# A change to a kernel

A Trainium2 kernel in raw Bass. Each change is traced through the code before it is run; then its result is given, and at the end why.

## The inputs

From the reference program:

~~~python
D_MODEL = 1024
BATCH = 1
SEQ = 128
DEPTH = 2
DEC_BATCH = 1
DEC_SEQ = 512
PAST_LEN = 128
GRID_W = 64
N_EVEN = (DEPTH + 1) // 2
N_ODD = DEPTH // 2
HA_HEADS = 4
HA_DK = 128
HA_DV = 128
HA_W = HA_HEADS * HA_DK
CHUNK = 32
MLA_HEADS = 8
MLA_DN = 64
MLA_DR = 32
MLA_DV = 64
MLA_Q_RANK = 384
MLA_KV_RANK = 256
ROPE_BASE = 10000.0
Q_BLOCK = 128
AB_IN = 5 * HA_W + MLA_Q_RANK + MLA_KV_RANK + MLA_DR
AB_OUT = HA_HEADS * HA_DV + MLA_HEADS * MLA_DV
AB_SPLITS = (HA_W, 2 * HA_W, 3 * HA_W, 4 * HA_W, 5 * HA_W, 5 * HA_W + MLA_Q_RANK, 5 * HA_W + MLA_Q_RANK + MLA_KV_RANK)
SC_W = 512
SC_K = 3
CF_W = 512
CF_K = 31
CD_IN = 3 * SC_W + 2 * CF_W
CD_OUT = SC_W + CF_W
CD_SPLITS = (SC_W, 2 * SC_W, 3 * SC_W, 3 * SC_W + CF_W)
N_GROUPS = 4
EXP_PER_GROUP = 8
N_EXPERTS = N_GROUPS * EXP_PER_GROUP
EXP_FF = 128
TOP_K = 2
ALPHA = (2.0 * DEPTH) ** 0.25
BETA = (8.0 * DEPTH) ** -0.25
LN_EPS = 1e-5
RMS_EPS = 1e-6
F32 = jnp.float32
~~~

The reference program's inputs, by name, type and shape:

~~~text
x_prompt: float32 [1, 128, 1024]
x_sample: float32 [1, 512, 1024]
state_hgrn_fwd: float32 [1, 1, 4, 128, 128]
state_hgrn_bwd: float32 [1, 1, 4, 128, 128]
cache_mla_ckv: float32 [1, 1, 128, 256]
cache_mla_krope: float32 [1, 1, 128, 32]
c: float32 [1, 1024]
c_ctx: float32 [1024]
mod_w: float32 [2, 1024, 6144]
mod_b: float32 [2, 6144]
ln_g: float32 [2, 2, 1024]
ln_b: float32 [2, 2, 1024]
ab_w_in: float32 [1, 1024, 3232]
ab_w_out: float32 [1, 1024, 1024]
hgrn_lb_logits: float32 [2, 2, 512]
hgrn_norm_g: float32 [1, 128]
mla_q_norm_g: float32 [1, 384]
mla_w_uq: float32 [1, 384, 768]
mla_kv_norm_g: float32 [1, 256]
mla_w_ukv: float32 [1, 256, 1024]
cd_w_in: float32 [1, 1024, 2560]
cd_w_out: float32 [1, 1024, 1024]
sc_conv_w: float32 [1, 3, 512]
cf_conv_w: float32 [1, 31, 512]
cf_conv_b: float32 [1, 512]
cf_ln_g: float32 [1, 512]
cf_ln_b: float32 [1, 512]
moe_w_group: float32 [2, 1024, 4]
moe_w_expert: float32 [2, 1024, 32]
moe_w_gate: float32 [2, 32, 1024, 128]
moe_w_up: float32 [2, 32, 1024, 128]
moe_w_down: float32 [2, 32, 128, 1024]
~~~

## The kernel

This version passes the check below. Parts that the changes do not touch are left out, as marked.

~~~python
import concourse.bass as bass
from concourse import mybir
from contextlib import ExitStack
import numpy as np
D = 1024
KD = D // 128
NT = 5
NLAT = 512
NTOK = 640
CH = 32
HA, DK = 4, 128
MH, DN, DR, DV = 8, 64, 32, 64
QR, KVR = 384, 256
AB_IN = 5 * 512 + QR + KVR + DR
NE, NG, EG, FF = 32, 4, 8, 128
# ... lines 16 to 23 left out
NEXTRA = 10
# ... lines 25 to 67 left out
FIRST_MODS = [("mod", 0), ("mod", 1), ("modb", 0), ("mod", 2), ("modb", 1), ("mod", 3), ("modb", 2), ("modb", 3)]
ATTN_MOD_TILE = 3
UNIT_MODS = [[("mod", 1, 3 * u), ("mod", 1, 3 * u + 1)] for u in range(4)]
STEP_MODS = {(u, 2): [("mod", 1, 3 * u + 2)] for u in range(4)}
STEP_MODS[0, 0] = [("modb", 1, 0), ("modb", 1, 1)]
STEP_MODS[0, 3] = [("modb", 1, 2)]
# ... lines 74 to 85 stand in the diff
            g += [("v", t) for t in range(6)]
            g += [("k", 0), ("q", 0), ("qP", 0)]
            steps = [(h, t) for h in range(MH) for t in range(NT)]
# ... lines 89 to 110 left out
            g += [("oaT", j) for j in range(4)]
        else:
# ... lines 113 to 121 stand in the diff
    ALU = mybir.AluOpType
    ACT = mybir.ActivationFunctionType
# ... lines 124 to 126 left out
    with ctx:
        def sb(name, shape, dt=f32):
            return ctx.enter_context(nc.sbuf_tensor(name, shape, dt))
        def sem(name):
            return ctx.enter_context(nc.semaphore(name))
        C = sb("consts", [128, NCONST])
        X = sb("x_tm", [128, NT, D])
        HT = sb("h_cm", [128, KD, NTOK])
        OT = sb("mix_cm", [128, KD, NTOK])
        W = sb("weights", [128, 3 * 4096])
        GR = sb("gate_rows", [128, 2048])
        LNR = sb("ln_rows", [128, 2, 1024])
        Z = sb("scratch", [128, 15360])
        MB2 = sb("mod_bias2", [2, 512])
        MR = sb("mod_row", [2, 2, 512])
        MC = sb("mod_cols", [128, 2, 2, KD, 2])
        CT = sb("c_cm", [128, 16])
        VC = sb("vectors_cm", [128, 43])
# ... lines 145 to 154 left out
        ZERO = sb("zero_state", [128, 128])
        HSS = sb("head_square_sums", [128, 20])
# ... lines 157 to 162 stand in the diff
        W12 = sb("pair_weights", [128, 2, NT])
        RUN = sb("running_count", [128, NE])
# ... lines 165 to 170 left out
        RI = sb("extra_pairs", [128, 1], i32)
        IXG = sb("gather_now", [128, 2], i32)
        IXY = sb("scatter_now", [128, 2], i32)
        PS = ctx.enter_context(nc.psum_tensor("ps", [128, 4, 1024], f32))
# ... lines 175 to 177 left out
        ident = const("ident")
# ... lines 179 to 182 left out
        slot_full = [sem(f"slot_full{i}") for i in range(4)]
        slot_free = [sem(f"slot_free{i}") for i in range(4)]
        w_full = [sem(f"w_full{i}") for i in range(3)]
        vec_step, act_step, pool_step = sem("vec_step"), sem("act_step"), sem("pool_step")
        d_const, d_vec, d_x, d_rows = sem("d_const"), sem("d_vec"), sem("d_x"), sem("d_rows")
        d_cache, d_kv_out, d_xr = sem("d_cache"), sem("d_kv_out"), sem("d_xr")
        c_silu, lb_exp_in, lb_exp = sem("c_silu"), sem("lb_exp_in"), sem("lb_exp")
        sq_ready, rms_in, rms_sd, norm_ready = sem("sq_ready"), sem("rms_in"), sem("rms_sd"), sem("norm_ready")
        kr_ready, q_raw, q_rot = sem("kr_ready"), sem("q_raw"), sem("q_rot")
        max_ready, exp_ready = sem("max_ready"), sem("exp_ready")
        h_zero, h_f, h_l, h_arg, h_exp, h_mul = (sem("h_zero"), sem("h_f"), sem("h_l"), sem("h_arg"),
                                                 sem("h_exp"), sem("h_mul"))
        h_vm, h_s0, d_state = sem("h_vm"), sem("h_s0"), sem("d_state")
        o_var, o_sd, o_ready = sem("o_var"), sem("o_sd"), sem("o_ready")
        ln_var, ln_sd, x_ready, h_ready = sem("ln_var"), sem("ln_sd"), sem("x_ready"), sem("h_ready")
        d_ln = sem("d_ln")
        d_mr, d_g1, d_r = [sem(f"d_mr{i}") for i in range(2)], sem("d_g1"), sem("d_r")
        tap_diag = sem("tap_diag")
        const_ready = sem("const_ready")
        d_hst = [sem(f"d_hst{i}") for i in range(2)]
        d_wr = sem("d_wr")
# ... lines 204 to 210 stand in the diff
        cd_out_v = sem("cd_out_v")
        d_out = sem("d_out")
        def moe_sems(l):
            names = ["w0", "w1", "w2", "w3", "xw0", "xw1", "g0", "g1", "t", "xa", "xv", "gu", "sg", "hid", "ht", "hidt",
                     "down", "ya", "yv", "s0", "s1", "s_ix", "pool_passed"]
            return {n: sem(f"moe{l}_{n}") for n in names}
        MS = [moe_sems(l) for l in range(2)]
        def ps(*name):
            return PS[:, GROUP[name] % 4, :]
        def open_group(pe, *name):
            n = GROUP[name]
            if n >= 4:
                pe.wait_ge(slot_free[n % 4], n // 4)
        def close_group(ins, *name):
            ins.then_inc(slot_full[GROUP[name] % 4], 1)
        def filled(eng, *name):
            eng.wait_ge(slot_full[GROUP[name] % 4], GROUP[name] // 4 + 1)
        def release(ins, *name):
            ins.then_inc(slot_free[GROUP[name] % 4], 1)
        def emptied(eng, *name):
            eng.wait_ge(slot_free[GROUP[name] % 4], GROUP[name] // 4 + 1)
# ... lines 232 to 249 left out
        OTF = OT[:, :, :].rearrange("p a b -> p (a b)")
# ... lines 251 to 271 left out
        ZT = z(6144, 2048).rearrange("p (b d) -> p b d", b=2)
        HB = z(8192, 2048).rearrange("p (b d) -> p b d", b=2)
# ... lines 274 to 285 left out
        LG = OTF[:, 0:180].rearrange("p (t c) -> p t c", t=NT)
        RT = OTF[:, 4096:5056].rearrange("p (a c) -> p a c", a=6)
        YB = OTF[:, 0:4096].rearrange("p (b k d) -> p b k d", b=2, k=2)
# ... lines 289 to 368 left out
        def _(sp):
# ... lines 370 to 404 left out
            for l in range(2):
# ... lines 406 to 409 left out
                for n in range(lo, hi):
                    load_item(n)
                    if n == 2:
                        sp.dma_start(X[:, 0:4, :], xs).then_inc(d_x, 16)
                        sp.dma_start(X[:, 4, :], A["x_prompt"][0]).then_inc(d_x, 16)
# ... lines 415 to 440 left out
                pairs = sp.value_load(RI[0:1, 0:1], min_val=0, max_val=NEXTRA // 2)
                with sp.If(pairs > 0):
                    with sp.Fori(0, pairs) as j:
                        for u in range(2):
                            e = sp.value_load(EXI[0:1, bass.ds(j * 2 + u, 1)], min_val=0, max_val=NE - 1)
                            sp.wait_ge(m["down"], NE + j * 2 + (u - 1))
                            load_expert(l, e, u, m[f"xw{u}"])
            for t in range(NT):
                sp.wait_ge(x_ready, 15 + t + 1)
                dst = O["y_sample"][0, t * 128:(t + 1) * 128, :] if t < 4 else O["y_prompt"][0]
                sp.dma_start(dst, X[:, t, :]).then_inc(d_out, 16)
            sp.wait_ge(d_out, 16 * NT)
        @block.gpsimd
        def _(pool):
            steps = [0]
            def chain(ins):
                steps[0] += 1
                ins.then_inc(pool_step, 1)
                pool.wait_ge(pool_step, steps[0])
# ... lines 460 to 501 left out
            pool.dma_start(X[:, 0:4, :], A["x_sample"][0].rearrange("(t p) d -> p t d", p=128)).then_inc(d_xr, 16)
            pool.dma_start(X[:, 4, :], A["x_prompt"][0]).then_inc(d_xr, 16)
            for l in range(2):
                m = MS[l]
                if l == 1:
                    pool.wait_ge(x_ready, 10)
                    for i in range(4 * PE_TAPS):
                        j, k = i // PE_TAPS, CFK - PE_TAPS + i % PE_TAPS
                        nc.gpsimd.tensor_scalar(DG[i], ident, CW[:, 4 * k + j:4 * k + j + 1], None, ALU.mult).then_inc(tap_diag, 1)
                pool.wait_ge(const_ready, 1)
                pool.dma_start(TBL.rearrange("(p a) c -> p (a c)", p=128), NOR[:, :]).then_inc(d_init, 16)
                for k in range(2):
                    if k == 0:
                        if l == 0:
                            filled(pool, "oaT", 3)
                        else:
                            pool.wait_ge(x_ready, 10)
                        pool.dma_start(LNR[:, 0, :], A["ln_g"][l, 0].partition_broadcast(128)).then_inc(d_ln, 16)
                        pool.dma_start(LNR[:, 1, :], A["ln_b"][l, 0].partition_broadcast(128)).then_inc(d_ln, 16)
                        pool.dma_start(WR[:, :, 0:4], A["moe_w_group"][l].rearrange("(k p) n -> p k n", p=128)).then_inc(d_wr, 16)
                        pool.dma_start(WR[:, :, 4:36], A["moe_w_expert"][l].rearrange("(k p) n -> p k n", p=128)).then_inc(d_wr, 16)
                        for t in range(NT):
                            pool.wait_ge(h_ready, 5 * l + t + 1)
                            pool.dma_start(HD[t * 128:(t + 1) * 128, :], HB[:, t % 2, :]).then_inc(d_hst[t % 2], 16)
                        pool.wait_ge(x_ready, 10 * l + 5)
                        pool.dma_start(LNR[:, 0, :], A["ln_g"][l, 1].partition_broadcast(128)).then_inc(m["s0"], 16)
                        pool.dma_start(LNR[:, 1, :], A["ln_b"][l, 1].partition_broadcast(128)).then_inc(m["s1"], 16)
# ... lines 529 to 551 left out
                def tiles(n0, h0, count):
                    for u in range(count):
# ... lines 554 to 563 left out
                        nc.gpsimd.indirect_dma_start(
                            out=YD[:, :], out_offset=bass.IndirectOffsetOnAxis(ap=IXY[:, par:par + 1], axis=0),
                            in_=ZT[:, par, :], in_offset=None,
                            bounds_check=2 * NTOK - 1, oob_is_err=False).then_inc(m[f"s{par}"], 16)
                emptied(pool, "tb", l)
# ... lines 569 to 573 left out
                pairs = pool.value_load(RI[0:1, 0:1], min_val=0, max_val=NEXTRA // 2)
                with pool.If(pairs > 0):
                    with pool.Fori(0, pairs) as j:
                        tiles(j * 2 + NE, j * 16 + 8 * NE, 2)
                pool.wait_ge(m["s0"], pairs * 16 + (16 + 8 * NE))
                pool.wait_ge(m["s1"], pairs * 16 + (16 + 8 * NE))
# ... lines 580 to 591 stand in the diff
        def _(act):
            steps = [0]
            def chain(ins):
                steps[0] += 1
# ... lines 596 to 602 stand in the diff
                for k in range(0, KD, 2):
                    filled(act, "xT", l, k)
                    A_(HT[:, k, 0:512], ps("xT", l, k)[:, 0:512], ACT.Identity,
                       bias=shift[:, k, 0:1], scale=scale[:, k, 0:1])
                    release(A_(HT[:, k, 512:640], ps("xT", l, k)[:, 512:640], ACT.Identity,
                               bias=shift[:, k, 1:2], scale=scale[:, k, 1:2]), "xT", l, k)
            act.wait_ge(d_vec, 16 * 9)
# ... lines 610 to 616 stand in the diff
            for t in range(NT):
                emptied(act, "cq", t)
                A_(z(6816 + 640 * t, QR), CQ[:, t, 0:QR], ACT.Square, accum_out=SS[:, t, 0:1])
# ... lines 620 to 622 left out
            for r in range(2):
                filled(act, "ckvT", r)
                release(A_(CKVT[:, r, :], ps("ckvT", r)[:, 0:768], ACT.Copy), "ckvT", r)
            for t in range(6):
                filled(act, "v", t)
                release(A_(VT[:, t, :], ps("v", t)[:, 0:512], ACT.Copy), "v", t)
            def kq_evac(h):
                b = h % 2
                filled(act, "k", h)
                release(A_(KT[0:64, b, :], ps("k", h)[0:64, 0:768], ACT.Copy), "k", h)
                filled(act, "q", h)
                ins = A_(QT[0:96, b, :], ps("q", h)[0:96, 0:640], ACT.Copy)
# ... lines 635 to 665 left out
            for u in range(4):
# ... lines 667 to 674 left out
                A_(KHAT[:, :, :], mid[:, :, :], ACT.Exp, scale=-1.0).then_inc(h_exp, 1)
# ... lines 676 to 679 left out
                for n in range(NT):
# ... lines 681 to 685 left out
                    release(A_(KTT[:, i % 2, :], ps("hk", u, n)[:, 0:256], ACT.Copy), "hk", u, n)
                    if d == 0 and n >= 1:
                        tt = n - 1
                        filled(act, "ho", u, tt)
                        release(A_(HO[:, tt, 256 * hp:256 * hp + 256], ps("ho", u, tt)[:, 0:256], ACT.Copy), "ho", u, tt)
                if d == 0:
                    filled(act, "ho", u, 4)
                    release(A_(HO[:, 4, 256 * hp:256 * hp + 256], ps("ho", u, 4)[:, 0:256], ACT.Copy), "ho", u, 4)
# ... lines 694 to 696 left out
            for j in range(4):
                filled(act, "oaT", j)
                release(A_(OT[:, j, :], ps("oaT", j)[:, 0:640], ACT.Copy), "oaT", j)
            def ln_sqrt(q):
                act.wait_ge(ln_var, q + 1)
                A_(RSD[:, q % 2, 0:1], RSD[:, q % 2, 0:1], ACT.Sqrt).then_inc(ln_sd, 1)
# ... lines 703 to 709 stand in the diff
                        for j in range(4):
                            filled(act, "cd", c, j)
# ... lines 712 to 714 left out
                            elif c == 2:
                                release(A_(SQ[:, j, 0:640], src[:, 0:640], f), "cd", c, j)
                            elif c == 4:
# ... lines 718 to 727 left out
                    for j in range(4):
                        act.wait_ge(cd_u, j + 1)
                        A_(OT[:, 4 + j, 0:512], CO[:, j, 0:512], ACT.Silu, bias=VC[:, 27 + j:28 + j], scale=VC[:, 23 + j:24 + j])
                        A_(OT[:, 4 + j, 512:640], CO[:, j, 527:655], ACT.Silu, bias=VC[:, 27 + j:28 + j],
                           scale=VC[:, 23 + j:24 + j]).then_inc(cd_out, 1)
                for t in range(NT + 2):
                    if t < NT:
                        ln_sqrt(10 * l + t)
# ... lines 736 to 740 left out
                               ps("hT", l, t).rearrange("p (k c) -> p k c", k=8), ACT.Copy), "hT", l, t)
# ... lines 742 to 745 left out
                def tiles(n0, h0, count):
                    def out_half(u):
                        act.wait_ge(m["down"], n0 + (u + 1))
                        act.wait_ge(m[f"s{u % 2}"], 16 + h0 + 16 * (u // 2))
                        A_(ZT[:, u % 2, 0:512], bank(6), ACT.Copy).then_inc(m["ya"], 1)
                    for u in range(count):
# ... lines 752 to 754 left out
                        A_(XGT[:, u % 2, 0:512], bank(0), ACT.Copy).then_inc(m["xa"], 1)
# ... lines 756 to 760 left out
                emptied(act, "tb", l)
# ... lines 762 to 765 left out
                act.wait_ge(rt_ready, l + 1)
                pairs = act.value_load(RI[0:1, 0:1], min_val=0, max_val=NEXTRA // 2)
# ... lines 768 to 775 stand in the diff
            V = nc.vector
            def chain(ins):
                steps[0] += 1
                ins.then_inc(vec_step, 1)
                dve.wait_ge(vec_step, steps[0])
            def mod_row(l, c):
# ... lines 782 to 784 left out
                if l or c >= 2:
                    pl, pc = divmod(12 * l + c - 2, 12)
                    if pc < 4:
                        filled(dve, "modb", pl, pc)
# ... lines 789 to 792 left out
            def mod_columns(l, c):
                filled(dve, "modb", l, c)
                i, half = c // 2, c % 2
                src = ps("modb", l, c)[:, 0:8].rearrange("p (k g) -> p k g", g=2)
# ... lines 797 to 803 stand in the diff
                    filled(dve, "xT", l, k)
                    for g, (a, b) in enumerate(((0, 512), (512, 640))):
                        ins = V.tensor_scalar(HT[:, k, a:b], ps("xT", l, k)[:, a:b], MC[:, l, 1, k, g:g + 1],
                                              MC[:, l, 0, k, g:g + 1], ALU.mult, ALU.add)
                    release(ins, "xT", l, k)
# ... lines 809 to 818 left out
            chain(V.reciprocal(LBS[:, 2, :], LBS[:, 2, :]))
# ... lines 820 to 825 left out
                        ins = V.tensor_scalar(PAY[:, k, t, c:c + 1], const("pidx"), 128.0 * t + k * c * NTOK, None, ALU.add)
            chain(ins)
# ... lines 828 to 834 stand in the diff
            dve.wait_ge(rms_sd, 1)
            chain(V.reciprocal(RR[:, :, :], RR[:, :, :]))
# ... lines 837 to 980 left out
            chain(V.tensor_reduce(HSS[:, :], SQB.rearrange("p (g v) -> p g v", v=128), AX.X, ALU.add))
# ... lines 982 to 986 left out
            chain(V.reciprocal(HSS[:, :], HSS[:, :]))
            chain(V.tensor_tensor(HO3, HO3, HSS[:, :].unsqueeze(2).to_broadcast([128, 20, 128]), ALU.mult))
            V.tensor_tensor(HOF, HOF, HGF, ALU.mult).then_inc(o_ready, 1)
            def ln_first(q):
                b = q % 2
                for s in range(2):
                    V.bn_stats(ST6[:, b, s, :], ZT[:, b, s * 512:s * 512 + 512]).then_inc(vec_step, 1)
                    steps[0] += 1
# ... lines 995 to 1007 stand in the diff
            def first_max(src, n, prio, out, tmp, mx):
                chain(V.tensor_reduce(mx, src, AX.X, ALU.max))
# ... lines 1010 to 1012 left out
                chain(V.tensor_reduce(tmp, out, AX.X, ALU.max))
                chain(V.tensor_tensor(out, out, tmp.unsqueeze(2).to_broadcast([128, NT, n]), ALU.is_equal))
            def gated_convolutions():
# ... lines 1016 to 1048 left out
                V.tensor_tensor(OT[:, 0:4, :], OT[:, 0:4, :], BG[:, :, :], ALU.mult).then_inc(cd_out_v, 1)
# ... lines 1050 to 1067 left out
                chain(V.reciprocal(RST, RST))
                for j in range(4):
                    V.tensor_tensor(CO[:, j, :], CO[:, j, :], RST, ALU.mult).then_inc(cd_u, 1)
# ... lines 1071 to 1079 stand in the diff
                dve.wait_ge(d_g1, 16 * (l + 1))
                def mod_for_experts(t):
                    b, g = t % 2, (0 if t < 4 else 1)
                    if t == 0:
                        dve.wait_ge(d_r, 48 * (l + 1))
                    if t >= 2:
                        filled(dve, "hT", l, t - 2)
# ... lines 1087 to 1092 stand in the diff
                    filled(dve, "y", l, t)
                    release(V.tensor_tensor(ZT[:, b, :], ps("y", l, t), G1[:, g, :], ALU.mult), "y", l, t)
                    emptied(dve, "y", l, t)
                    chain(V.scalar_tensor_tensor(out=ZT[:, b, :], in0=X[:, t, :], scalar=ALPHA, in1=ZT[:, b, :],
# ... lines 1097 to 1109 stand in the diff
                D4 = RT[:, 0, 0:20].rearrange("p (t g) -> p t g", t=NT)
                V.tensor_tensor(D4, gl, gm.unsqueeze(2).to_broadcast([128, NT, 4]), ALU.subtract).then_inc(rt_exp_in, 1)
# ... lines 1112 to 1115 left out
                chain(V.tensor_reduce(EI, RT[:, 1, :].rearrange("p (t g e) -> p t e g", t=NT, g=4), AX.X, ALU.add))
# ... lines 1117 to 1124 left out
                chain(V.tensor_reduce(sume, D4, AX.X, ALU.add))
                chain(V.tensor_scalar(pg, ex, 1.0, None, ALU.add))
                chain(V.tensor_tensor(pg, pg, sume, ALU.mult))
                chain(V.reciprocal(W12[:, 0, :], pg))
                chain(V.tensor_tensor(W12[:, 1, :], W12[:, 0, :], ex, ALU.mult))
# ... lines 1130 to 1137 left out
                    chain(V.tensor_tensor(CM[:, t, :], ps("ct", l)[:, t * 32:t * 32 + 32], RUN[:, :], ALU.add))
                    ins = V.tensor_tensor(RUN[:, :], ps("ct", l)[:, 512 + t * 32:512 + t * 32 + 32], RUN[:, :], ALU.add)
# ... lines 1140 to 1180 left out
                chain(V.tensor_copy(TI[:, :], ps("tb", l)[:, 0:NTILE]))
                release(V.tensor_copy(TY[:, :], ps("tb", l)[:, NTILE:2 * NTILE]), "tb", l)
                def tiles(n0, h0, count):
# ... lines 1184 to 1186 left out
                    def out_half(u):
                        dve.wait_ge(m["down"], n0 + (u + 1))
                        dve.wait_ge(m[f"s{u % 2}"], 16 + h0 + 16 * (u // 2))
                        V.tensor_copy(ZT[:, u % 2, 512:1024], bank(7)).then_inc(m["yv"], 1)
# ... lines 1191 to 1206 left out
                pairs = dve.value_load(RI[0:1, 0:1], min_val=0, max_val=NEXTRA // 2)
                with dve.Fori(0, NI) as i:
                    tiles(i * U, i * (8 * U), U)
                with dve.If(pairs > 0):
# ... lines 1211 to 1232 stand in the diff
            def mod_product(l, c, lo=0, hi=KD):
                if lo == 0:
                    weights(pe, "mod", l, c)
                    open_group(pe, "mod", l, c)
                w = slot3(WITEM[("mod", l, c)]["slot"]).rearrange("p (k n) -> p k n", k=8)
                for k in range(lo, hi):
                    ins = T.matmul(ps("mod", l, c)[0:2, 0:512], CT[:, :].rearrange("p (g k) -> p k g", g=2)[:, k, :],
                                   w[:, k, :], start=(k == 0), stop=(k == KD - 1))
                if hi == KD:
                    close_group(ins, "mod", l, c)
            def mod_turn(l, c):
                emptied(pe, "mod", l, c)
                open_group(pe, "modb", l, c)
                for b in range(4):
                    ins = T.matmul(ps("modb", l, c)[:, 2 * b:2 * b + 2], MR[:, c % 2, b * 128:b * 128 + 128],
                                   C[0:2, 0:2], start=True, stop=True)
# ... lines 1249 to 1262 stand in the diff
                    for k in range(KD):
                        ins = T.matmul(ps(*name)[:, a:b], w[:, k, col:col + 128], HT[:, k, a:b],
                                       start=(k == 0), stop=(k == KD - 1))
                close_group(ins, *name)
            def project_tm(name, src, t, parts):
                open_group(pe, *name)
                for at, w in parts:
                    for k in range(KD):
                        ins = T.matmul(ps(*name)[:, at:at + w.shape[2]], src[:, k, t * 128:t * 128 + 128], w[:, k, :],
                                       start=(k == 0), stop=(k == KD - 1))
                close_group(ins, *name)
# ... lines 1274 to 1279 left out
            T.matmul(v[:, 0:16], V1[:, :], C[0:16, 0:16], start=True, stop=True)
            T.matmul(v[:, 16:59], V2[:, :], C[0:43, 0:43], start=True, stop=True)
            close_group(T.matmul(v[:, 64:188], V3[:, :], C[0:124, 0:124], start=True, stop=True), "vec")
            emptied(pe, "vec")
# ... lines 1284 to 1290 stand in the diff
            pe.wait_ge(norm_ready, NT)
            pe.wait_ge(d_cache, 32)
            for r in range(3):
                open_group(pe, "cqT", r)
                for t in range(NT):
                    ins = T.transpose(ps("cqT", r)[:, t * 128:t * 128 + 128], CQ[:, t, r * 128:r * 128 + 128], ident)
                close_group(ins, "cqT", r)
            for r in range(2):
                open_group(pe, "ckvT", r)
                srcs = [CQ[:, t, QR + r * 128:QR + r * 128 + 128] for t in range(4)]
                srcs += [CC[:, r * 128:r * 128 + 128], CQ[:, 4, QR + r * 128:QR + r * 128 + 128]]
                for t, src in enumerate(srcs):
                    ins = T.transpose(ps("ckvT", r)[:, t * 128:t * 128 + 128], src, ident)
                close_group(ins, "ckvT", r)
            open_group(pe, "krT")
            srcs = [CQ[:, t, 640:672] for t in range(4)] + [CC[:, KVR:288], CQ[:, 4, 640:672]]
            for t, src in enumerate(srcs):
                ins = T.matmul(ps("krT")[64:96, t * 128:t * 128 + 128], src, ident, start=True, stop=True)
            close_group(ins, "krT")
            perm = const("perm", slice(64, 96))
            emptied(pe, "krT")
            open_group(pe, "krP")
            close_group(T.matmul(ps("krP")[64:96, 0:512], perm, KRS[64:96, :], start=True, stop=True), "krP")
# ... lines 1314 to 1398 left out
            for u in range(4):
# ... lines 1400 to 1425 left out
                for n in range(NT):
# ... lines 1427 to 1431 left out
                    open_group(pe, "ho", u, n)
                    for hh in range(2):
                        h = 2 * hp + hh
                        T.matmul(ps("ho", u, n)[:, hh * 128:hh * 128 + 128], SC[:, d, i % 2, hh, :],
                                 HV[:, t, h * 128:h * 128 + 128], start=True, stop=False, skip_group_check=True)
                        for step in range(4):
                            j = step if d == 0 else 3 - step
                            ins = T.matmul(ps("ho", u, n)[32 * j:32 * j + 32, hh * 128:hh * 128 + 128],
                                           QTIL[:, hh, t * 128 + 32 * j:t * 128 + 32 * j + 32], state_before(i, n, step, hh),
                                           start=False, stop=(step == 3), skip_group_check=True)
                    close_group(ins, "ho", u, n)
# ... lines 1443 to 1445 left out
            for j in range(4):
                open_group(pe, "oaT", j)
                for t in range(NT):
                    ins = T.transpose(ps("oaT", j)[:, t * 128:t * 128 + 128], HO[:, t, j * 128:j * 128 + 128], ident)
                close_group(ins, "oaT", j)
# ... lines 1451 to 1458 stand in the diff
                            project_cm(("cd", c, j), w, j * 128)
                    pe.wait_ge(cd_up, 1)
                    for j in range(4):
                        pe.wait_ge(tap_diag, PE_TAPS * (j + 1))
                        open_group(pe, "cv", j)
                        for i in range(PE_TAPS):
                            k = CFK - PE_TAPS + i
                            for at, a, n in ((0, 0, 512), (512, 527, 128)):
                                ins = T.matmul(ps("cv", j)[:, at:at + n], DG[PE_TAPS * j + i], UP[:, j, a + k:a + k + n],
                                               start=(i == 0), stop=(i == PE_TAPS - 1))
                        close_group(ins, "cv", j)
                    emptied(pe, "cv", 3)
                    for name, src in (("mean", CO), ("var", SQ)):
                        pe.wait_ge(cd_conv if name == "mean" else cd_sq, 4 if name == "mean" else 1)
                        open_group(pe, name)
                        for b in range(2):
                            for j in range(4):
                                ins = T.matmul(ps(name)[:, b * 512:b * 512 + 328], const("ones"), src[:, j, b * 328:b * 328 + 328],
                                               start=(j == 0), stop=(j == 3))
                        close_group(ins, name)
                if l == 0:
                    for j in range(4):
                        emptied(pe, "oaT", j)
                else:
# ... lines 1483 to 1504 stand in the diff
                close_group(T.matmul(ps("ct", l)[:, 512:672], const("ones"), RT[:, 5, :], start=True, stop=True), "ct", l)
                pe.wait_ge(d_tb, 16 * (l + 1))
                open_group(pe, "tb", l)
                for c in range(2):
                    ins = T.matmul(ps("tb", l)[:, NTILE * c:NTILE * (c + 1)], TBR.rearrange("n (s c) -> n c s", c=2)[:, c, :],
# ... lines 1510 to 1516 stand in the diff
                    def transposes(u):
                        pe.wait_ge(m[f"g{u % 2}"], h0 + 16 * (u // 2 + 1))
                        pe.wait_ge(m["xa"], 1 + n0 + u)
                        pe.wait_ge(m["xv"], 1 + n0 + u)
                        for k in range(KD):
                            ins = T.transpose(bank(k // 4)[:, (k % 4) * 128:(k % 4) * 128 + 128],
                                              XG[:, u % 2, k * 128:k * 128 + 128], ident)
                        ins.then_inc(m["t"], 1)
                    def gate_up(u):
# ... lines 1526 to 1531 left out
                        for k in range(KD):
                            ins = T.matmul(bank(2 + u % 2)[:, 0:256], XGT[:, u % 2, k * 128:k * 128 + 128], w[:, k, :],
                                           start=(k == 0), stop=(k == KD - 1))
                        ins.then_inc(m["gu"], 1)
                    def down(u):
                        pe.wait_ge(m["hid"], n0 + (u + 1))
                        T.transpose(bank(4 + u % 2)[:, 0:128], HID[:, u % 2, :], ident).then_inc(m["ht"], 1)
# ... lines 1539 to 1553 left out
                pairs = pe.value_load(RI[0:1, 0:1], min_val=0, max_val=NEXTRA // 2)
                with pe.Fori(0, NI) as i:
                    tiles(i * U, i * (8 * U), U, lambda u: pe.wait_ge(m[f"w{u % 4}"], i * 96 + 48 * (u // 4 + 1)))
                with pe.If(pairs > 0):
                    with pe.Fori(0, pairs) as j:
                        tiles(j * 2 + NE, j * 16 + 8 * NE, 2, lambda u: pe.wait_ge(m[f"xw{u}"], j * 48 + 48))
# ... lines 1560 to 1582 left out
~~~

## The check

Each version is built for the chip and then run in the instruction-level simulator with its race detector on. The run must end, and the outputs must be finite and agree with the reference within bounds. A version can fail by a data race, a semaphore race, a deadlock, NaN or inf, wrong values, a read of memory that it has not written, or a refusal by the build. The simulator fills memory that was never written with NaN and refuses most reads of bytes that still belong to an earlier tile.

## Change 1, to the kernel above

~~~diff
--- before.py
+++ after.py
@@ -74,12 +74,14 @@
 STEP_MODS[1, 0] = [("modb", 1, 3)]
 CD_ORDER = (3, 4, 0, 1, 2)
 PE_TAPS = 7
+OUT_ORDER = [("y", 0), ("y", 1), ("y", 2), ("hT", 0), ("y", 3), ("hT", 1), ("lg", 0), ("y", 4), ("hT", 2), ("lg", 1),
+             ("hT", 3), ("lg", 2), ("hT", 4), ("lg", 3), ("lg", 4)]
 def psum_groups():
     g = [("vec",)]
     for l in range(2):
         if l == 0:
             g += [(kind, 0, c) for kind, c in FIRST_MODS]
-        g += [("xT", l, k) for k in range(KD)]
+        g += [("xT", l, k) for k in range(KD if l == 0 else NT)]
         if l == 0:
             g += [("cq", t) for t in range(NT)]
             g += [("cqT", r) for r in range(3)] + [("ckvT", r) for r in range(2)] + [("krT",), ("krP",)]
@@ -113,9 +115,8 @@
             g += [("cd", c, j) for c in CD_ORDER for j in range(4)]
             g += [("cv", j) for j in range(4)]
             g += [("mean",), ("var",)]
-        g += [("y", l, t) for t in range(NT)]
-        g += [("hT", l, t) for t in range(NT)]
-        g += [("lg", l), ("ct", l), ("tb", l)]
+        g += [(kind, l, t) for kind, t in OUT_ORDER]
+        g += [("ct", l), ("tb", l)]
     return {name: n for n, name in enumerate(g)}
 def build(nc, A, O):
     f32, i32, bf16 = mybir.dt.float32, mybir.dt.int32, mybir.dt.bfloat16
@@ -157,6 +158,7 @@
         ST6 = sb("ln_stats", [128, 2, 2, 6])
         MV = sb("ln_mean_var", [128, 2, 2])
         RSD = sb("ln_rstd", [128, 2, 2])
+        NB = sb("ln_shift", [128, 2])
         WR = sb("router_w", [128, KD, 36])
         RS = sb("router_small", [128, 10, 8])
         O4 = sb("group_onehot", [128, NT, 4])
@@ -204,7 +206,8 @@
         rt_slots, d_init, d_scat, d_tb = sem("rt_slots"), sem("d_init"), sem("d_scat"), sem("d_tb")
         rt_exp_in, rt_exp, rt_mask, rt_ready = sem("rt_exp_in"), sem("rt_exp"), sem("rt_mask"), sem("rt_ready")
         d_yl = [sem(f"d_yl{i}") for i in range(2)]
-        y_used = sem("y_used")
+        y_used, y_scaled = sem("y_used"), sem("y_scaled")
+        ln_shift, ln_normed = sem("ln_shift_ready"), sem("ln_normed")
         moe_done = sem("moe_done")
         cd_pad, cd_conv, cd_sq, cd_sd, cd_u = (sem("cd_pad"), sem("cd_conv"), sem("cd_sq"), sem("cd_sd"), sem("cd_u"))
         cd_out, cd_up = sem("cd_out_a"), sem("cd_up")
@@ -580,12 +583,22 @@
                 pool.wait_ge(m["g0"], pairs * 16 + (16 + 8 * NE))
                 pool.wait_ge(m["g1"], pairs * 16 + (16 + 8 * NE))
                 pool.sem_inc(moe_done, 1)
+                def affine(t):
+                    b = (10 * l + 5 + t) % 2
+                    pool.wait_ge(m["s0"], pairs * 16 + (16 + 8 * NE))
+                    pool.wait_ge(ln_normed, 5 * l + t + 1)
+                    chain(nc.gpsimd.tensor_tensor(ZT[:, b, :], ZT[:, b, :], LNR[:, 0, :], ALU.mult))
+                    nc.gpsimd.tensor_tensor(X[:, t, :], ZT[:, b, :], LNR[:, 1, :], ALU.add).then_inc(x_ready, 1)
                 for t in range(NT):
                     if t >= 2:
                         pool.wait_ge(y_used, 5 * l + t - 1)
                     for k in range(2):
                         pool.dma_start(YB[:, t % 2, k, :],
                                        YD[k * NTOK + t * 128:k * NTOK + (t + 1) * 128, :]).then_inc(d_yl[t % 2], 16)
+                    if t >= 2:
+                        affine(t - 2)
+                affine(3)
+                affine(4)
             pool.wait_ge(d_kv_out, 32)
             pool.wait_ge(d_state, 64)
         @block.scalar
@@ -596,7 +609,8 @@
                 ins.then_inc(act_step, 1)
                 act.wait_ge(act_step, steps[0])
             A_ = nc.scalar.activation
-            def h_evac(l):
+            def h_evac0():
+                l = 0
                 for c in range(4):
                     emptied(act, "modb", l, c)
                 shift, scale = MC[:, l, 0], MC[:, l, 1]
@@ -610,7 +624,14 @@
             A_(V1[:, :], V1[:, :], ACT.Silu).then_inc(c_silu, 1)
             act.wait_ge(lb_exp_in, 1)
             A_(LBS[:, 0:2, :], LBS[:, 0:2, :], ACT.Exp).then_inc(lb_exp, 1)
-            h_evac(0)
+            def h_evac1(t):
+                g = 0 if t < 4 else 1
+                filled(act, "xT", 1, t)
+                for k in range(KD):
+                    ins = A_(HT[:, k, t * 128:t * 128 + 128], ps("xT", 1, t)[:, k * 128:k * 128 + 128], ACT.Identity,
+                             bias=MC[:, 1, 0, k, g:g + 1], scale=MC[:, 1, 1, k, g:g + 1])
+                release(ins, "xT", 1, t)
+            h_evac0()
             for t in range(NT):
                 filled(act, "cq", t)
                 release(A_(CQ[:, t, :], ps("cq", t)[:, 0:672], ACT.Copy), "cq", t)
@@ -703,7 +724,6 @@
             for l in range(2):
                 m = MS[l]
                 if l == 1:
-                    h_evac(1)
                     act.wait_ge(cd_pad, 2)
                     for c in CD_ORDER:
                         f = ACT.Sigmoid if c == 4 else ACT.Copy
@@ -768,8 +788,25 @@
                 with act.If(pairs > 0):
                     with act.Fori(0, pairs) as j:
                         tiles(j * 2 + NE, j * 16 + 8 * NE, 2)
+                def scale_first(t):
+                    yb = t % 2
+                    act.wait_ge(d_yl[yb], ((3 if yb == 0 else 2) * l + t // 2 + 1) * 32)
+                    A_(YB[:, yb, 0, :], YB[:, yb, 0, :], ACT.Copy, scale=W12[:, 0, t:t + 1]).then_inc(y_scaled, 1)
+                if l == 0:
+                    for c in range(4):
+                        emptied(act, "modb", 1, c)
+                scale_first(0)
                 for t in range(NT):
-                    ln_sqrt(10 * l + 5 + t)
+                    q, b = 10 * l + 5 + t, (10 * l + 5 + t) % 2
+                    if t + 1 < NT:
+                        scale_first(t + 1)
+                    ln_sqrt(q)
+                    act.wait_ge(ln_shift, 5 * l + t + 1)
+                    A_(ZT[:, b, :], ZT[:, b, :], ACT.Identity, bias=NB[:, b:b + 1], scale=RSD[:, b, 1:2]).then_inc(ln_normed, 1)
+                    if l == 0 and t >= 1:
+                        h_evac1(t - 1)
+                if l == 0:
+                    h_evac1(4)
         @block.vector
         def _(dve):
             steps = [0]
@@ -797,7 +834,8 @@
                 release(V.tensor_scalar(MC[:, l, i, 4 * half:4 * half + 4, :], src, float(i), None, ALU.add), "modb", l, c)
             def drain_mod(kind, l, c):
                 (mod_row if kind == "mod" else mod_columns)(l, c)
-            def h_evac(l):
+            def h_evac0():
+                l = 0
                 for c in range(4):
                     emptied(dve, "modb", l, c)
                 for k in range(1, KD, 2):
@@ -828,7 +866,7 @@
             V.memset(NOR[:, :], NOROW).then_inc(const_ready, 1)
             for kind, c in FIRST_MODS:
                 drain_mod(kind, 0, c)
-            h_evac(0)
+            h_evac0()
             dve.wait_ge(sq_ready, NT)
             chain(V.tensor_scalar(RR[:, :, 0:1], SS[:, :, 0:1], 1.0 / QR, RMS_EPS, ALU.mult, ALU.add))
             V.tensor_scalar(RR[:, :, 1:2], SS[:, :, 1:2], 1.0 / KVR, RMS_EPS, ALU.mult, ALU.add).then_inc(rms_in, 1)
@@ -995,13 +1033,12 @@
                 dve.wait_ge(vec_step, steps[0])
                 chain(V.bn_aggr(MV[:, b, :], ST6[:, b, :, :]))
                 V.tensor_scalar(RSD[:, b, 0:1], MV[:, b, 1:2], LN_EPS, None, ALU.add).then_inc(ln_var, 1)
-            def ln_second(q, t, k):
+            def ln_second(q, t, l):
                 b = q % 2
                 dve.wait_ge(ln_sd, q + 1)
                 chain(V.reciprocal(RSD[:, b, 1:2], RSD[:, b, 0:1]))
                 chain(V.tensor_scalar(ZT[:, b, :], ZT[:, b, :], MV[:, b, 0:1], RSD[:, b, 1:2], ALU.subtract, ALU.mult))
-                if k % 2 == 0:
-                    dve.wait_ge(d_ln, 16 * (k + 2))
+                dve.wait_ge(d_ln, 32 * (l + 1))
                 chain(V.tensor_tensor(ZT[:, b, :], ZT[:, b, :], LNR[:, 0, :], ALU.mult))
                 V.tensor_tensor(X[:, t, :], ZT[:, b, :], LNR[:, 1, :], ALU.add).then_inc(x_ready, 1)
                 dve.wait_ge(x_ready, q + 1)
@@ -1071,9 +1108,9 @@
             for l in range(2):
                 m = MS[l]
                 if l == 1:
+                    dve.wait_ge(x_ready, 10)
                     V.memset(CXP[:, :, :], 0.0).then_inc(cd_pad, 1)
                     V.memset(UP[:, :, :], 0.0).then_inc(cd_pad, 1)
-                    h_evac(1)
                     gated_convolutions()
                 if l == 0:
                     dve.wait_ge(d_xr, 32)
@@ -1087,6 +1124,9 @@
                         dve.wait_ge(d_hst[b], 16 * ((3 if b == 0 else 2) * l + (t - 2) // 2 + 1))
                     chain(V.tensor_tensor(HB[:, b, :], X[:, t, :], R4[:, g, :], ALU.mult))
                     V.tensor_tensor(HB[:, b, :], HB[:, b, :], R3[:, g, :], ALU.add).then_inc(h_ready, 1)
+                def logits(t):
+                    filled(dve, "lg", l, t)
+                    release(V.tensor_copy(LG[:, t, :], ps("lg", l, t)[:, 0:36]), "lg", l, t)
                 for t in range(NT):
                     q, g = 10 * l + t, (0 if t < 4 else 1)
                     b = q % 2
@@ -1097,13 +1137,15 @@
                                                  op0=ALU.mult, op1=ALU.add))
                     ln_first(q)
                     if t >= 1:
-                        ln_second(q - 1, t - 1, 2 * l)
+                        ln_second(q - 1, t - 1, l)
                         mod_for_experts(t - 1)
-                ln_second(10 * l + 4, 4, 2 * l)
+                    if t == 4:
+                        logits(0)
+                ln_second(10 * l + 4, 4, l)
                 mod_for_experts(4)
-                filled(dve, "lg", l)
-                release(V.tensor_copy(LG[:, :, :], ps("lg", l)[:, 0:180].rearrange("p (t c) -> p t c", t=NT)), "lg", l)
-                emptied(dve, "lg", l)
+                for t in range(1, NT):
+                    logits(t)
+                emptied(dve, "lg", l, 4)
                 gl, el = LG[:, :, 0:4], LG[:, :, 4:36]
                 gm, tmp, m1, m2, sume, ex, pg = [RS[:, i, 0:5] for i in range(7)]
                 first_max(gl, 4, const("prio4"), O4[:, :, :], tmp, gm)
@@ -1211,22 +1253,31 @@
                     with dve.Fori(0, pairs) as j:
                         tiles(j * 2 + NE, j * 16 + 8 * NE, 2)
                 dve.wait_ge(moe_done, l + 1)
+                def ln_scale_shift(t):
+                    q = 10 * l + 5 + t
+                    b = q % 2
+                    dve.wait_ge(ln_sd, q + 1)
+                    chain(V.reciprocal(RSD[:, b, 1:2], RSD[:, b, 0:1]))
+                    V.scalar_tensor_tensor(out=NB[:, b:b + 1], in0=MV[:, b, 0:1], scalar=-1.0, in1=RSD[:, b, 1:2],
+                                           op0=ALU.mult, op1=ALU.mult).then_inc(ln_shift, 1)
                 for t in range(NT):
                     q, g = 10 * l + 5 + t, (0 if t < 4 else 1)
                     b, yb = q % 2, t % 2
                     cnt = ((3 if yb == 0 else 2) * l + t // 2 + 1) * 32
                     dve.wait_ge(d_yl[yb], cnt)
-                    chain(V.tensor_scalar(YB[:, yb, 0, :], YB[:, yb, 0, :], W12[:, 0, t:t + 1], None, ALU.mult))
+                    dve.wait_ge(y_scaled, 5 * l + t + 1)
                     chain(V.scalar_tensor_tensor(out=YB[:, yb, 0, :], in0=YB[:, yb, 1, :], scalar=W12[:, 1, t:t + 1],
                                                  in1=YB[:, yb, 0, :], op0=ALU.mult, op1=ALU.add))
+                    if t >= 1:
+                        ln_scale_shift(t - 1)
+                    if t >= 2:
+                        dve.wait_ge(x_ready, q - 1)
                     V.tensor_tensor(ZT[:, b, :], YB[:, yb, 0, :], R5[:, g, :], ALU.mult).then_inc(y_used, 1)
                     dve.wait_ge(y_used, 5 * l + t + 1)
                     chain(V.scalar_tensor_tensor(out=ZT[:, b, :], in0=X[:, t, :], scalar=ALPHA, in1=ZT[:, b, :],
                                                  op0=ALU.mult, op1=ALU.add))
                     ln_first(q)
-                    if t >= 1:
-                        ln_second(q - 1, t - 1, 2 * l + 1)
-                ln_second(10 * l + 9, 4, 2 * l + 1)
+                ln_scale_shift(4)
         @block.tensor
         def _(pe):
             T = nc.tensor
@@ -1249,14 +1300,23 @@
                 close_group(ins, "modb", l, c)
             def side(kind, l, c):
                 (mod_product if kind == "mod" else mod_turn)(l, c)
-            def x_transposes(l):
+            def x_transposes0():
                 for k in range(KD):
-                    open_group(pe, "xT", l, k)
+                    open_group(pe, "xT", 0, k)
                     for t in range(NT):
-                        ins = T.transpose(ps("xT", l, k)[:, t * 128:t * 128 + 128], X[:, t, k * 128:k * 128 + 128], ident)
-                    close_group(ins, "xT", l, k)
+                        ins = T.transpose(ps("xT", 0, k)[:, t * 128:t * 128 + 128], X[:, t, k * 128:k * 128 + 128], ident)
+                    close_group(ins, "xT", 0, k)
                 for k in range(KD):
-                    emptied(pe, "xT", l, k)
+                    emptied(pe, "xT", 0, k)
+            def x_transposes1():
+                for t in range(NT):
+                    pe.wait_ge(x_ready, 5 + t + 1)
+                    open_group(pe, "xT", 1, t)
+                    for k in range(KD):
+                        ins = T.transpose(ps("xT", 1, t)[:, k * 128:k * 128 + 128], X[:, t, k * 128:k * 128 + 128], ident)
+                    close_group(ins, "xT", 1, t)
+                for t in range(NT):
+                    emptied(pe, "xT", 1, t)
             def project_cm(name, w, col):
                 open_group(pe, *name)
                 for a, b in ((0, 512), (512, 640)):
@@ -1284,7 +1344,7 @@
             for kind, c in FIRST_MODS:
                 side(kind, 0, c)
             pe.wait_ge(d_x, 32)
-            x_transposes(0)
+            x_transposes0()
             wa, wb = w8(weights(pe, "cqa")), w8(weights(pe, "cqb"), AB_IN - 3072)
             for t in range(NT):
                 project_tm(("cq", t), HT, t, [(0, wa), (512, wb)])
@@ -1451,8 +1511,7 @@
             for l in range(2):
                 m = MS[l]
                 if l == 1:
-                    pe.wait_ge(x_ready, 10)
-                    x_transposes(1)
+                    x_transposes1()
                     for c in CD_ORDER:
                         w = w8(weights(pe, "cd", c))
                         for j in range(4):
@@ -1483,22 +1542,23 @@
                     pe.wait_ge(cd_out_v, 1)
                     pe.wait_ge(cd_out, 4)
                 w0, w1 = w8(weights(pe, "wo", l, 0)), w8(weights(pe, "wo", l, 1))
-                for t in range(NT):
-                    project_tm(("y", l, t), OT, t, [(0, w0), (512, w1)])
-                for t in range(NT):
-                    pe.wait_ge(h_ready, 5 * l + t + 1)
-                    open_group(pe, "hT", l, t)
-                    for k in range(KD):
-                        ins = T.transpose(ps("hT", l, t)[:, k * 128:k * 128 + 128], HB[:, t % 2, k * 128:k * 128 + 128], ident)
-                    close_group(ins, "hT", l, t)
-                pe.wait_ge(d_wr, 32 * (l + 1))
-                open_group(pe, "lg", l)
-                for t in range(NT):
-                    emptied(pe, "hT", l, t)
-                    for k in range(KD):
-                        ins = T.matmul(ps("lg", l)[:, t * 36:t * 36 + 36], HT[:, k, t * 128:t * 128 + 128], WR[:, k, :],
-                                       start=(k == 0), stop=(k == KD - 1))
-                close_group(ins, "lg", l)
+                for kind, t in OUT_ORDER:
+                    if kind == "y":
+                        project_tm(("y", l, t), OT, t, [(0, w0), (512, w1)])
+                    elif kind == "hT":
+                        pe.wait_ge(h_ready, 5 * l + t + 1)
+                        open_group(pe, "hT", l, t)
+                        for k in range(KD):
+                            ins = T.transpose(ps("hT", l, t)[:, k * 128:k * 128 + 128], HB[:, t % 2, k * 128:k * 128 + 128], ident)
+                        close_group(ins, "hT", l, t)
+                    else:
+                        pe.wait_ge(d_wr, 32 * (l + 1))
+                        emptied(pe, "hT", l, t)
+                        open_group(pe, "lg", l, t)
+                        for k in range(KD):
+                            ins = T.matmul(ps("lg", l, t)[:, 0:36], HT[:, k, t * 128:t * 128 + 128], WR[:, k, :],
+                                           start=(k == 0), stop=(k == KD - 1))
+                        close_group(ins, "lg", l, t)
                 pe.wait_ge(rt_mask, l + 1)
                 open_group(pe, "ct", l)
                 T.matmul(ps("ct", l)[:, 0:160], const("tri"), RT[:, 5, :], start=True, stop=True)
@@ -1510,7 +1570,8 @@
                                    C[0:NTILE, 0:NTILE], start=True, stop=True)
                 close_group(ins, "tb", l)
                 emptied(pe, "hT", l, 4)
-                emptied(pe, "lg", l)
+                for t in range(1, NT):
+                    emptied(pe, "lg", l, t)
                 emptied(pe, "ct", l)
                 emptied(pe, "tb", l)
                 def tiles(n0, h0, count, arrived):
~~~

### Trace

1. Hunks in order.
   - `OUT_ORDER` interleaves y, hT and lg. `psum_groups` gives xT of layer 1 five groups (per token tile) and splits lg into five groups.
   - New `NB` [128,2] f32, and new semaphores `y_scaled`, `ln_shift`, `ln_normed`.
   - Pool: `affine(t)` applies `LNR` to `ZT`, writes `X` and increments `x_ready`.
   - ACT: `h_evac0`, `h_evac1(t)`, `scale_first`, and the normalisation of `ZT`.
   - DVE: `h_evac0`, `ln_second` reworked, a wait on `x_ready` 10 in layer 1, `logits(t)`, and a second norm split through `ln_scale_shift`.
   - PE: `x_transposes0/1`, the `OUT_ORDER` loop, and `emptied` per lg.

2. PSUM slots. Do open, fill and release close a cycle? Relative indices: y0=0, y1=1, y2=2, hT0=3, y3=4, hT1=5, lg0=6, y4=7, hT2=8, lg1=9, hT3=10, lg2=11, hT4=12, lg3=13, lg4=14, ct=15, tb=16.
   - hT0 needs `h_ready` 1. DVE gives it in its trip t=1, which needs only y0 and y1.
   - y3 needs y0 freed. hT1 needs y1 freed and `h_ready` 2, from trip t=2 (y2). lg0 needs y2 and hT0 freed. y4 needs hT0 freed by ACT.
   - hT2 needs y3 freed and `h_ready` 3, from trip t=3, whose `filled(dve, "hT", l, 0)` is already met.
   - hT3 needs lg0 freed. `logits(0)` runs in trip t=4 after `mod_for_experts(3)`, and lg0 was issued before y4.
   - hT4 needs hT2 freed and `h_ready` 5, which comes after `filled` hT2. lg3 needs lg1 freed, which comes after `mod_for_experts(4)`; that waits on nothing later than hT2. lg4 needs hT3, ct needs lg2, tb needs hT4.
   The PE loop and the numbering use one list, so they agree. No cycle is found. The condition around ACT's hT copies is left out; its loop still places `ln_sqrt` first in each trip.

3. `LG` is `OTF[:, 0:180]`, which is part of `OT[:, 0, :]`. Could `logits(0)` overwrite OT while y reads it? It runs after `filled(dve, "y", l, 4)` in the same trip. y4 is the last projection and matmuls complete in program order, so every OT read is over. The later readers of `LG` wait on `emptied(dve, "lg", l, 4)`, released by the last of the in-order VectorE copies.

4. PE before the expert tiles. The removed `emptied(pe, "lg", l)` becomes lg1 to lg4. lg0 is implied, because hT3 took its slot after its release. Banks 0 to 7 are therefore free.

5. Second norm, layer 0, q=5+t.
   - t=0 (b=1): ACT waits `d_yl[0]` ≥ 32, scales, and sets `y_scaled` 1. DVE combines, writes `ZT`, sets `y_used` 1 and `ln_var` 6. ACT has meanwhile done `scale_first(1)` and takes `ln_sqrt(5)`.
   - ACT then waits `ln_shift` 1. DVE gives it in trip t=1, which needs `y_scaled` 2, already given.
   - ACT t=1 starts with `scale_first(2)`. Pool issues that load after `y_used` 1, before `affine(0)`.
   - DVE t=2 gives `ln_shift` 2, then waits `x_ready` q-1=6, which is `affine(0)`; that needs `ln_normed` 1, already given.
   - `h_evac1(0)` on ACT needs xT 1,0, hence `x_ready` 6. Pool reaches it without further ACT work.
   - t=3: pool loads after `y_used` 2, then `affine(1)` needs `ln_normed` 2. Given before `h_evac1(0)`.
   - t=4: DVE waits `x_ready` 8, from `affine(2)`. It needs `ln_normed` 3, and ACT gets `ln_shift` 3 in DVE trip 3. The last `ln_scale_shift(4)` gives 5, and `affine(3)` and `affine(4)` bring `x_ready` to 10. The chain ends.

6. Are the reused buffers guarded?
   - `ZT[b]`: DVE trip t rewrites it after `x_ready` for t-2, so pool's read is complete. For t=0 and 1 the scatters are covered by `moe_done`.
   - `RSD[:, b, 1:2]` and `NB[b]`: `ln_scale_shift(t)` runs in trip t+1, after trip t has waited for `affine(t-2)`, which follows ACT's read.
   - `YB[yb]`: the reload waits `y_used`, which follows the chained combine and `y_scaled`. ACT's write is thus before the DMA. ACT's `d_yl` wait is also passed before that next DMA increments, so no foreign increment can meet it.
   - `W12`: chained on DVE before the tb release, and ACT has `emptied(act, "tb", l)`.

7. `LNR`. The second pair is loaded with `m["s0"]` and `m["s1"]`. `affine` waits only s0; is the bias row covered? Pool has already executed `pool.wait_ge(m["s1"], pairs * 16 + (16 + 8 * NE))`. For layer 1 the new load follows pool's wait on `x_ready` 10, so `affine(4)` has finished. The first-norm wait 16*(k+2) with k=2l equals 32*(l+1), unchanged.

8. `x_ready` now has two incrementers. DVE makes 1 to 5, pool 6 to 10, DVE 11 to 15, pool 16 to 20. The handover 5→6 is carried by the DVE-ACT-pool chain, and 10→11 by `dve.wait_ge(x_ready, 10)`. SP waits 15+t+1 for outputs, which matches.

9. Layer 1 input. The removed DVE `h_evac(1)` would leave the memset of `UP` unordered against pool's `ZT` reads; the added `x_ready` 10 wait stands before it. `x_transposes1` waits 5+t+1 per tile and fills 8·128=1024 columns, one slot. xT 1,4 needs xT 1,0 freed, which ACT does in trip 1. PE then waits all five emptied, so `HT` is complete. `MC` is guarded by `emptied(act, "modb", 1, c)`, issued before the first use. `X[:, t]` is written by pool after DVE's read of it.

10. Values and operands. `NB` = mean·(-1)·rstd, and Identity gives x·rstd - mean·rstd, the same norm. Columns use g=0 for t<4 and g=1 for t=4, as before. Pool's `tensor_tensor` touches only SBUF, and its RAW on `ZT` goes through `chain`. `ACT.Copy` with a [128,1] `scale`: the Trainium skill on ScalarE gives scale as an immediate or a per-partition pointer, with ids 4, 128 and 129 getting Prelu / Copy / Reciprocal operand handling. That is the least certain operand. `NB` adds 8 bytes per partition.

11. Weighing. No cycle, unordered pair or wrong count appears in the printed lines. The riskiest new access is DVE's rewrite of `ZT[b]` against pool's `affine`, closed by `dve.wait_ge(x_ready, q - 1)`. Residual risk lies in Copy's pointer scale and in unseen aliases or names. The forecast is a pass.

Verdict before the run: it passes the check (chance of passing: 83 in 100).

### Result

The version passed the check.

## Why change 1 passed

A near version failed with a data race:

~~~text
RaceCondition: Single-core race (core 0)
WRITE(scratch) without proper synchronization with prior op READ(scratch) which is Pool instruction #286, but this WRITE is only synchronized with Pool instructions through #284.
Prior Instruction I-1232 :  PL TensorTensor wait:S[pool_step]>=4 out=[dt.float32@x_tm_set+3072:[[5120, 128], [1, 1024]]] in=[dt.float32@scratch_set+6144:[[15360, 128], [1, 1024]], dt.float32@ln_rows_set+1024:[[2048, 128], [1, 1024]]] op=AluOpType.add  update:S[x_ready]++1
Current Instruction I-4477 : DVE Memset out=[dt.float32@scratch_set+5300:[[15360, 128], [1, 2740]]] mode=Const constant=0  update:S[cd_pad]++1
~~~

From that version to this one:

~~~diff
--- before.py
+++ after.py
@@ -1109,4 +1109,5 @@
                 m = MS[l]
                 if l == 1:
+                    dve.wait_ge(x_ready, 10)
                     V.memset(CXP[:, :, :], 0.0).then_inc(cd_pad, 1)
                     V.memset(UP[:, :, :], 0.0).then_inc(cd_pad, 1)
~~~

The second layer norm now ends on another engine. Pool's `affine(t)` reads `ZT` and increments `x_ready`, so DVE finishing its own loop no longer means `ZT` is free. DVE's last wait on `x_ready` there is `dve.wait_ge(x_ready, q - 1)` at t=4 in layer 0: q=9, value 8, which covers only `affine(2)`. DVE then enters layer 1 and clears scratch. The line that closes this is `dve.wait_ge(x_ready, 10)` before the two memsets. It is met only after `affine(4)`.

The near version differs by that line alone. Its message pairs a DVE memset of scratch columns 5300 to 8039, which increments `cd_pad`, with Pool's read of `ZT` at columns 6144 to 7167. The Pool output at `x_tm` offset 3072 is tile t=3, and b=(5+3)%2=0, so the read is the final add of `affine(3)`. The message says that the memset is synchronized with Pool only through #284, while the read is #286. This fits a wait that ends at `affine(2)`, since each `affine` issues two tensor instructions.

The deciding rule is the message's: a write needs synchronization with the prior read. The Trainium skill's overview agrees that engines run in parallel unless a semaphore orders them.

The trace in hindsight. The forecast was right. Step 9 decided it: it names the `UP` memset against Pool's `ZT` reads and the added wait on 10. The near version's message confirms this. Step 11 ranked a different access as riskiest, the `ZT[b]` rewrite closed by `dve.wait_ge(x_ready, q - 1)`, though that wait covers only through `affine(2)` at the loop's end. One reason in step 9 is false: it blames the removed DVE `h_evac(1)` for leaving the memset unordered, but that call stood after both memsets and never ordered them. The order was lost because the final add of the second norm moved from DVE's `ln_second` to Pool's `affine`.

The pass settles for the simulator the doubt in step 10 about Copy with a [128,1] `scale`. It does not settle it for a chip. The placement of `UP` in step 9 rests on left-out lines, and step 2 left part of ACT's hT loop unseen.

To carry over. When the last stage of a loop moves to another engine, find the highest completion count that the old engine still waits for at loop exit, and check that its next write to the shared scratch waits for the final count.
